# A change to a kernel

A Trainium2 kernel in raw Bass for eight cores. Each change is traced through the code before it is run; then its result is given, and at the end why.

## The inputs

From the reference program:

~~~python
D_MODEL = 1024
BATCH = 4
SEQ = 4096
DEPTH = 1
ATTN_HEADS = 4
ATTN_HEAD_DIM = 64
ATTN_WIDTH = ATTN_HEADS * 2 * ATTN_HEAD_DIM
CONV_WIDTH = D_MODEL // 2
CONV_K = 3
Q_BLOCK = 128
NORM_EPS = 1e-6
LAMBDA_PARAM_STD = 0.1
IN_SPLITS = (
    ATTN_WIDTH,
    ATTN_WIDTH,
    ATTN_WIDTH,
    ATTN_WIDTH,
    CONV_WIDTH,
    CONV_WIDTH,
    CONV_WIDTH,
    CONV_WIDTH,
    D_MODEL,
    D_MODEL,
)
IN_COLS = sum(IN_SPLITS)
kernel_name = "hybrid_diffattn_shortconv_gated_merge"
def setup_inputs(seed: int = 0) -> dict:
    key = jax.random.key(seed)
    ks = jax.random.split(key, 16)
    f32 = jnp.float32
    nrm = lambda k, shape, s: jax.random.normal(k, shape, f32) * s
    return {
        "x": nrm(ks[0], (BATCH, SEQ, D_MODEL), 1.0),
        "w_in": nrm(ks[1], (DEPTH, D_MODEL, IN_COLS), D_MODEL ** -0.5),
        "lambda_q1": nrm(ks[2], (DEPTH, ATTN_HEAD_DIM), LAMBDA_PARAM_STD),
        "lambda_k1": nrm(ks[3], (DEPTH, ATTN_HEAD_DIM), LAMBDA_PARAM_STD),
        "lambda_q2": nrm(ks[4], (DEPTH, ATTN_HEAD_DIM), LAMBDA_PARAM_STD),
        "lambda_k2": nrm(ks[5], (DEPTH, ATTN_HEAD_DIM), LAMBDA_PARAM_STD),
        "subln_gain": 1.0 + nrm(ks[6], (DEPTH, 2 * ATTN_HEAD_DIM), 0.02),
        "conv_w": nrm(ks[7], (DEPTH, CONV_K, CONV_WIDTH), CONV_K ** -0.5),
        "w_attn_o": nrm(ks[8], (DEPTH, ATTN_WIDTH, D_MODEL), ATTN_WIDTH ** -0.5),
        "w_conv_o": nrm(ks[9], (DEPTH, CONV_WIDTH, D_MODEL), CONV_WIDTH ** -0.5),
        "b_merge": nrm(ks[10], (DEPTH, 2 * D_MODEL), 0.01),
        "w_out": nrm(ks[11], (DEPTH, D_MODEL, D_MODEL), D_MODEL ** -0.5),
        "g_pre": 1.0 + nrm(ks[12], (DEPTH, D_MODEL), 0.02),
        "g_post": 1.0 + nrm(ks[13], (DEPTH, D_MODEL), 0.02),
    }
~~~

## The kernel

This version passes the check below. Parts that the changes do not touch are left out, as marked.

~~~python
import contextlib
import math
import ml_dtypes
import numpy as np
import concourse.bass as bass
import concourse.mybir as mybir
from concourse.bass_utils import run_bass_kernel_spmd
F32 = mybir.dt.float32
BF16 = mybir.dt.bfloat16
AF = mybir.ActivationFunctionType
ALU = mybir.AluOpType
D = 1024
KC = 8
NT = 4096
NOWN = 2048
NB = 16
EPS = 1e-6
LAM_INIT = 0.8 - 0.6 * math.exp(-0.3 * 0)
SLOPES = [2.0 ** (-8.0 * (i + 1) / 4) for i in range(4)]
NPT = 4
NZ = 2
NR = 6
NX = 10
NOS = 4
FIRST = 4
VECTOR_SUMS = 2
PIECE_KDS = ((0,), (1,))
Z_AHEAD = 0
PACE = 0.05
BACKLOG = 3.5
AHEAD_MAX = 0.5
CONV_LAG = 1
TAP_RANK = 5
JOIN_LEAD = 0.35
KQ_QUOTA = 1.0
BLOCKS = []
for t_ in range(4):
    BLOCKS += [(0, 4 * t_ + d_) for d_ in range(4)] + [(1, 4 * t_ + d_) for d_ in range(4)]
BLOCKS.append((2, 0))
NBLK = len(BLOCKS)
STAT = [[0], [1], [2], [3]] + [[n, n + 1] for n in range(4, NBLK - 1, 2)] + [[NBLK - 1]]
STAT_OF = {n: k for k, blocks in enumerate(STAT) for n in blocks}
NSTAT = len(STAT)
SPREAD = {3: [4], 4: [5], 5: [6], 6: [7, 8], 7: [9, 10], **{k: [k + 3] for k in range(8, NSTAT - 3)}}
NORM = {3: [4], 4: [5], 5: [6], 6: [7, 8], **{k: [k + 2] for k in range(7, NSTAT - 2)}}
REST = {3: [5], 4: [6], 5: [7, 8], 6: [9, 10], **{k: [k + 4] for k in range(7, NSTAT - 4)}}
def group_units(s):
    def full(j):
        return [(j, [(qb, qb) for qb in range(4)], False)]
    def diag(dl, place=None):
        return [(4 * s + dl, [(qb, qb if place is None else place) for qb in range(dl, 4)], True)]
    ds = [diag(1) + diag(3, 0), diag(2), diag(0)]
    if s == 0:
        return [ds[2], ds[0], ds[1]]
    gu = []
    for k in range(4):
        gu += [full(j) for j in range(k * s, (k + 1) * s)] + ds[k:k + 1]
    return gu
GROUPS = [(s, h) for one, two in ((3, 0), (2, 1)) for h in range(4) for s in (one, two)]
S_ORDER = [3, 0, 2, 1]
UNITS = []
# ... lines 62 to 64 left out
NU = len(UNITS)
NG = len(GROUPS)
PIECES = [(n, kds) for n in range(NU) for kds in PIECE_KDS]
PIECES_OF = [[p for p, (n, _) in enumerate(PIECES) if n == u] for u in range(NU)]
MASKED = [n for n in range(NU) if any(dg for _, _, dg in UNITS[n][3])]
def ncols(n):
    return sum(len(cols) for _, cols, _ in UNITS[n][3])
# ... lines 72 to 87 left out
def av_list(n, kds, masked):
    _, s, h, segs, first, _ = UNITS[n]
    order = []
    for j, cols, dg in segs:
        for k, (qb, cb) in enumerate(cols):
            if (dg and k == 0) == masked:
                order += [(kd, m, qb, cb, j) for kd in kds for m in range(2)]
    if first:
        order.sort(key=lambda x: (2 if x[1] == 0 else 0) + (x[2] == 3) * (1 if x[1] else -1))
    elif h:
        order.sort(key=lambda x: (x[0], x[1]))
    return order
# ... lines 100 to 117 left out
def late_tiles(early):
    out = []
    for h in range(1, 4):
        out += [("k", 1, 3, h)] + [("k", 0, t, h) for t in range(4)] + [("q", 0, t, h) for t in S_ORDER]
    return [x for x in out if x not in early]
KQ_STEPS = key_query_steps()
KQ_EARLY = [x for step in KQ_STEPS for x in step]
KQ_LATE = late_tiles(KQ_EARLY)
KQ_RING = {("k", 2): 0, ("q", 2): 1, ("k", 3): 2, ("q", 3): 3}
CONV_W = 4
MERGE_W = 20
SIDE_STEPS = {"kq": 8, "z": 8, "tr": 1, "halo": 2, "cc": 8, "cx": 8, "cb": 8, "zc": 8}
SIDE_MM = {"kq": 0.2155, "z": 0.228, "tr": 0.24, "halo": 0.22, "cc": 0.2155, "cx": 0.2155, "cb": 0.2155, "zc": 0.2155}
NSIDE = len(KQ_LATE) + NG + NG - 1 + 4 + 4 * 16
# ... lines 132 to 136 left out
    def did(eng, item, cost):
        order[eng].append(item)
        clock[eng] += cost
        end[item] = clock[eng] + lag[eng]
    def when(*items):
        t = 0.0
        for it in items:
            if it not in end:
                return None
            t = max(t, end[it])
        return t
# ... lines 148 to 172 left out
    def av_of_unit(n):
        out = [("av", p) for p in PIECES_OF[n]]
        return out + ([("avm", n)] if n in MASKED else [])
    def av_of_group(g):
        return av_of_unit([n for n in range(NU) if UNITS[n][0] == g][-1])
# ... lines 178 to 258 left out
                def rank(c):
                    kind = c[2][0]
                    if kind == "qk":
                        return 0
                    if kind in ("side", "open"):
                        if nx["av"] == len(PIECES):
                            return 1
                        return 1 if ahead < PACE and slack < BACKLOG else 4
                    if kind == "avm":
                        return 2
                    return 3
# ... lines 270 to 506 left out
def tanh_slot(x):
    return 2 + x[1] % 2 if x[0] == "z" else x[2] % 2
class Once:
    def __init__(self, engine):
        self.engine = engine
        self.seen = {}
    def wait_ge(self, sem, value):
        if self.seen.get(id(sem), 0) < value:
            self.seen[id(sem)] = value
            self.engine.wait_ge(sem, value)
def build_program():
    nc = bass.Bass("TRN2", target_bir_lowering=False)
    def din(name, shape, dt=F32):
        return nc.dram_tensor(name, list(shape), dt, kind="ExternalInput").ap()
# ... lines 521 to 537 left out
    out_own = nc.dram_tensor("out_own", [NOWN, D], F32, kind="ExternalOutput").ap()
# ... lines 539 to 557 left out
    with contextlib.ExitStack() as st:
        K = 1024
        ARENA_BYTES = 212736
        arena = st.enter_context(nc.sbuf_tensor("arena", [128, ARENA_BYTES // 2], BF16))
        psum = st.enter_context(nc.psum_tensor("psum", [128, 8, 512], F32))
        def reg(off, nbytes, dt):
            assert off + nbytes <= ARENA_BYTES, (off, nbytes)
            a = arena[:, off // 2:(off + nbytes) // 2]
            return a.bitcast(F32) if dt == F32 else a
        def bank(b):
            return psum[:, b, :]
        def bank_bf16(b):
            return psum[:, b, :].bitcast(BF16)
        o = 0
        def take(n):
            nonlocal o
            r = o
            o += (n + 63) // 64 * 64
            return r
# ... lines 577 to 599 left out
        V = reg(v_off, 33280, BF16).rearrange("p (j h e) -> p j h e", j=32, h=4)
        kt_off = take(32 * K)
        KT = [reg(kt_off + h * 8 * K, 8 * K, BF16) for h in range(4)]
        qt_off = take(16 * K)
        QT = [reg(qt_off + h * 4 * K, 4 * K, BF16) for h in range(4)]
# ... lines 605 to 612 left out
        PT = [reg(a, 4 * K, BF16).rearrange("p (a q) -> p a q", a=4) for a in (pt_off, pt_off + 4 * K, pt_off + 8 * K, spare_off)[:NPT]]
        late_ring = [take(2 * K), take(2 * K)]
        r0 = o
# ... lines 616 to 622 left out
        squares = [reg(qt_off + (2 + i) * 4 * K, 4 * K, F32) for i in range(2)]
        sums = [reg(r0 + (13 + i) * K, K, F32) for i in range(2)]
        roots = [reg(r0 + (15 + i) * K, K, F32) for i in range(2)]
        rms = [reg(r0 + (17 + i) * K, K, F32) for i in range(2)]
        sum_hi, sum_lo = [[reg(take(512), 512, BF16) for _ in range(2)] for _ in range(2)]
        lam_t = reg(r0 + 19 * K + 512, 512, F32)
        assert o <= ARENA_BYTES, o
        o = r0
        ring = [reg(a, 2 * K, BF16).rearrange("p (a b) -> p a b", a=KC) for a in [take(2 * K) for _ in range(4)] + late_ring]
        wz_off = take(8 * K)
# ... lines 633 to 651 left out
        S_EPSD = small[:, 0:1]
# ... lines 653 to 656 left out
        S_NLAM = small[:, 8:9]
        S_NEGH = small[:, 12:16]
        S_R = [small[:, 16 + 8 * i:24 + 8 * i] for i in range(2)]
        S_L = [small[:, 32 + 8 * i:40 + 8 * i] for i in range(2)]
        S_LL = [small[:, 48 + 8 * i:56 + 8 * i] for i in range(2)]
        S_SS = [small[:, 64 + 4 * i:68 + 4 * i] for i in range(2)]
        S_MS = [small[:, 72 + 4 * i:76 + 4 * i] for i in range(2)]
        S_RS = [small[:, 80 + 4 * i:84 + 4 * i] for i in range(2)]
# ... lines 665 to 667 left out
        def sem(name):
            return st.enter_context(nc.semaphore("s_" + name))
        d_x = [sem(f"x_landed{b}") for b in range(NX)]
        d_gcol = sem("gain_landed")
        d_fsc = sem("fsc_landed")
        d_wv = [sem(f"wv_landed{q}") for q in range(4)]
# ... lines 674 to 682 left out
        d_last = [sem(f"last_stored{b}") for b in range(2)]
        s_eps = sem("eps_set")
        s_onesb = sem("ones_set")
        s_square = sem("block_squared")
        s_level = sem("square_sums_halved")
        s_sum = sem("square_sums")
        s_vsum = sem("square_sums_by_vector")
        s_hi = sem("sums_rounded")
        s_lo = sem("sums_rest")
        s_sqmm = sem("sums_spread")
        s_root = sem("sums_root")
# ... lines 694 to 739 left out
        H = 16 * NBLK
        n_tanh = len(tanh_tiles)
        def x_source(n):
            kd, i = BLOCKS[n]
            return x_halo if kd == 2 else x_turn[kd * 16 + i]
        def tokens_of(n):
            return 32 if BLOCKS[n][0] == 2 else 128
        def normed(n):
            return KC * (STAT_OF[n] + 1)
        def wait_sums(queue, n):
            if n < VECTOR_SUMS:
                queue.wait_ge(s_vsum, n + 1)
            else:
                queue.wait_ge(s_sum, n - VECTOR_SUMS + 1)
        def x_landed(n):
            return 16 * (n // NX + 1)
        def kq_dst(what, kd, t, h):
            if what == "k":
                c0 = (kd * 4 + t) * 512
                return KT[h][:, c0:c0 + 512]
            return QT[h][:, t * 512:(t + 1) * 512]
        def oacc(m, qb):
            bk, k = (4 + m, qb) if qb < 3 else (6, m)
            return bank(bk)[:, k * 130:k * 130 + 130], bk
        def ring_landed(w):
            return 16 * (w // NR + 1)
        OUT = [4 * t + d for t in S_ORDER for d in range(4)]
        NM = KC * 4
        LAST_TURN = S_ORDER.index(GROUPS[NG - 1][0])
        def partner_keys_used(t):
            return max(k for k, x in enumerate(KQ_EARLY) if x[0] == "k" and x[1:3] == (1, t)) + 1
        def sync_program(engine):
            sp = Once(engine)
            def x_load(n):
                if n >= NX:
                    sp.wait_ge(s_normed, normed(n - NX))
                w = KC * tokens_of(n)
                engine.dma_start(out=xr[:, n % NX, :, :].rearrange("p a b -> p (a b)")[:, 0:w], in_=x_source(n)).then_inc(d_x[n % NX], 16)
            x_load(0)
            engine.dma_start(out=gcol, in_=gpre_d).then_inc(d_gcol, 16)
            engine.dma_start(out=fsc, in_=fsc_d).then_inc(d_fsc, 16)
            x_load(1)
            x_load(2)
            sp.wait_ge(d_wv[0], 16)
            x_load(3)
            sp.wait_ge(d_wv[2], 16)
            for n in range(4, NX):
                x_load(n)
# ... lines 788 to 798 left out
            def residual(n):
                if n < NB:
                    if n >= NOS:
                        sp.wait_ge(s_oadd, n - NOS + 1)
                    engine.dma_start(out=xres[n % NOS], in_=x_perm[OUT[n] * 128:(OUT[n] + 1) * 128, :]).then_inc(d_xres[n % NOS], 16)
# ... lines 804 to 817 left out
            sp.wait_ge(d_last[1], 16)
        def tensor_program(engine):
            pe = Once(engine)
            def sums_spread(k):
                w = sum(tokens_of(n) for n in STAT[k])
                pe.wait_ge(s_onesb, 1)
                pe.wait_ge(s_hi, k + 1)
                pe.wait_ge(s_lo, k + 1)
                if k >= 2:
                    pe.wait_ge(s_root, k - 1)
                engine.matmul(bank(k % 2)[:, 0:w], lhsT=onesb, rhs=sum_hi[k % 2][:, 0:w], start=True, stop=False)
                engine.matmul(bank(k % 2)[:, 0:w], lhsT=onesb, rhs=sum_lo[k % 2][:, 0:w], start=False, stop=True).then_inc(s_sqmm, 1)
            def block_ready(n):
                pe.wait_ge(s_normed, normed(n))
            def value_bank(n):
                return 2 + n if n < FIRST else 2 + n % 2
            def values(n, steps=range(KC)):
                kd, i = BLOCKS[n]
                block_ready(n)
                if n >= FIRST:
                    pe.wait_ge(s_v, n - 1)
                for kc in steps:
                    pe.wait_ge(d_wv[kc // 2], 16)
                    h = hTo[:, kc, i * 128:(i + 1) * 128] if kd == 0 else hTp[(i // 4) % 2][:, kc, (i % 4) * 128:(i % 4 + 1) * 128]
                    mm = engine.matmul(bank(value_bank(n)), lhsT=h, rhs=wv[kc // 2][:, kc % 2, :], start=(kc == 0), stop=(kc == KC - 1))
                if kc == KC - 1:
                    mm.then_inc(s_vmm, 1)
            def kq_step(what, kd, t, h, bk, kc):
                if (what, h) in KQ_RING and (what, kd, t, h) in KQ_LATE:
                    w = ring[KQ_RING[what, h]]
                else:
                    w = wk[h] if what == "k" else wq[h]
                rhs = hTo[:, kc, t * 512:(t + 1) * 512] if kd == 0 else hTp[t % 2][:, kc, :]
                return engine.matmul(bank(bk), lhsT=w[:, kc, :], rhs=rhs, start=(kc == 0), stop=(kc == KC - 1))
            sums_spread(0)
            values(0, range(0, 4))
            sums_spread(1)
            values(1, range(0, 4))
            sums_spread(2)
            values(0, range(4, 6))
            values(1, range(4, 6))
            values(2, range(0, 6))
            for n in range(3):
                values(n, range(6, KC))
            sums_spread(3)
            tile = 0
            for n in range(NBLK):
                k = STAT_OF[n]
                if 3 <= n < NBLK - 1:
                    values(n)
                if n == STAT[k][0]:
                    for ahead in SPREAD.get(k, ()):
                        sums_spread(ahead)
                for what, kd, t, h in KQ_STEPS[n]:
                    if tile < 4:
                        pe.wait_ge(s_v, FIRST)
                    if tile >= 4:
                        pe.wait_ge(s_kq, tile - 3)
                    pe.wait_ge((d_wk if what == "k" else d_wq)[h], 16)
                    for b in range(8 * t + 4 * kd, 8 * t + 4 * kd + 4):
                        block_ready(b)
                    for kc in range(KC):
                        mm = kq_step(what, kd, t, h, 4 + tile % 4, kc)
                    mm.then_inc(s_kqmm, 1)
                    tile += 1
            for n in range(NBLK):
# ... lines 884 to 886 left out
            def scores(p):
# ... lines 888 to 892 left out
                for kd in kds:
# ... lines 894 to 898 left out
                    for j, cols, _ in segs:
                        kcol = (kd * 16 + j) * 128
                        q0, c0, w = cols[0][0], cols[0][1], len(cols)
                        for m in range(2):
                            mm = engine.matmul(psum[:, 2 * kd + m, c0 * 128:(c0 + w) * 128], lhsT=KT[h][64 * m:64 * m + 64, kcol:kcol + 128],
                                               rhs=QT[h][64 * m:64 * m + 64, s * 512 + q0 * 128:s * 512 + (q0 + w) * 128],
                                               start=True, stop=True, skip_group_check=True)
                mm.then_inc(s_score, 1)
            opened = {}
            def products(n, kds, masked):
# ... lines 909 to 977 left out
            def side_taken(bk):
                if bk in SIDE_BANK:
                    pe.wait_ge(s_out, max(i for i, b in enumerate(SIDE_BANK) if b == bk) + 1)
            for m in range(NM):
# ... lines 982 to 1004 left out
                for br, half in ((0, gattnT), (1, gconvT)):
# ... lines 1006 to 1017 left out
                    for c in range(4):
                        mm = engine.matmul(bank(b0 + 2 + br), lhsT=ring[(w + 2) % NR][:, 4 * br + c, :], rhs=half[:, c, t * 512:(t + 1) * 512],
                                           start=(c == 0), stop=(c == 3))
                    mm.then_inc(s_branch, 1)
            pe.wait_ge(d_wo, 16)
            for n in range(NB):
# ... lines 1024 to 1031 left out
                for half in range(2):
                    for j in range(KC):
                        mm = engine.matmul(bank(b0 + half), lhsT=yT[:, j, i * 128:(i + 1) * 128], rhs=wo[:, j, half * 512:(half + 1) * 512],
                                           start=(j == 0), stop=(j == KC - 1))
                    mm.then_inc(s_omm, 1)
        def scalar_program(engine):
            act = Once(engine)
            def square(n):
                if n >= NBLK:
                    return
                w = KC * tokens_of(n)
                act.wait_ge(d_x[n % NX], x_landed(n))
                if n >= 2:
                    wait_sums(act, n - 2)
                engine.activation(out=squares[n % 2][:, 0:w], in_=xr[:, n % NX, :, :].rearrange("p a b -> p (a b)")[:, 0:w],
                                  func=AF.Square).then_inc(s_square, 1)
            def round_sums(k):
                w = sum(tokens_of(n) for n in STAT[k])
                wait_sums(act, STAT[k][-1])
                if k >= 2:
                    act.wait_ge(s_sqmm, k - 1)
                engine.copy(out=sum_hi[k % 2][:, 0:w], in_=sums[k % 2][:, 0:w]).then_inc(s_hi, 1)
            def root(k):
                w = sum(tokens_of(n) for n in STAT[k])
                act.wait_ge(s_eps, 1)
                act.wait_ge(s_sqmm, k + 1)
                if k >= 2:
                    act.wait_ge(s_recip, k - 1)
                engine.activation(out=roots[k % 2][:, 0:w], in_=bank(k % 2)[:, 0:w], func=AF.Sqrt, bias=S_EPSD, scale=1.0 / D).then_inc(s_root, 1)
            square(0)
            round_sums(0)
            square(1)
            root(0)
            round_sums(1)
            square(2)
            root(1)
            round_sums(2)
            root(2)
            square(3)
            round_sums(3)
            root(3)
            for n in STAT[4]:
                square(n)
            round_sums(4)
            tile, squared = 0, 6
            for n in range(NBLK):
                k = STAT_OF[n]
                if n == STAT[k][0]:
                    for ahead in SPREAD.get(k, ()):
                        root(ahead)
                while n >= 3 and squared <= min(n + NX, 2 * n + 1, NBLK - 1):
                    square(squared)
                    squared += 1
                if n == STAT[k][-1]:
                    for ahead in REST.get(k, ()):
                        round_sums(ahead)
                if n == NBLK - 4:
                    act.wait_ge(s_lamsum, 2)
                    engine.activation(out=S_E1, in_=S_S1, func=AF.Exp).then_inc(s_lamexp, 1)
                    engine.activation(out=S_E2, in_=S_S2, func=AF.Exp).then_inc(s_lamexp, 1)
                for what, kd, t, h in KQ_STEPS[n]:
                    act.wait_ge(s_kqmm, tile + 1)
                    engine.copy(out=kq_dst(what, kd, t, h), in_=bank(4 + tile % 4)).then_inc(s_kq, 1)
                    tile += 1
            def exponentials(p):
                n = PIECES[p][0]
                act.wait_ge(s_score, p + 1)
                if n >= NPT:
                    act.wait_ge(s_av, unit_rank[n - NPT])
                for a0, a1, c0, c1, bias in exp_calls(p):
                    ins = engine.activation(out=PT[n % NPT][:, a0:a1, c0 * 128:c1 * 128], in_=psum[:, a0:a1, c0 * 128:c1 * 128],
                                            func=AF.Exp, bias=bias, scale=0.125)
                ins.then_inc(s_prob, 1)
            def side_tanh(i):
                x = SIDES[i]
                slot = tanh_slot(x)
                users = [k for k in tanh_tiles if k < i and tanh_slot(SIDES[k]) == slot]
                if users:
                    y = SIDES[users[-1]]
                    if y[0] == "z":
                        act.wait_ge(s_out, users[-1] + 1)
                    else:
                        act.wait_ge(s_cgate, 4 * y[1] + y[2] + 1)
                act.wait_ge(s_full, i + 1)
                engine.activation(out=tt[slot], in_=bank(SIDE_BANK[i]), func=AF.Tanh, scale=0.5).then_inc(s_tanh, 1)
# ... lines 1117 to 1136 left out
            def out_root(n):
                act.wait_ge(s_eps4, 1)
                engine.activation(out=sdf[:, n:n + 1], in_=ssf[:, n:n + 1], func=AF.Sqrt, bias=S_EPSD, scale=1.0 / D).then_inc(s_oroot, 1)
# ... lines 1140 to 1156 left out
            engine.dma_start(out=out_own[i * 128:(i + 1) * 128, 512:1024], in_=ostage[n % NOS][:, 512:1024]).then_inc(d_last[1], 16)
        def vector_program(engine):
            ve = Once(engine)
            def sum_squares(n):
                ve.wait_ge(s_square, n + 1)
                engine.tensor_reduce(out=sums[STAT_OF[n] % 2][:, 0:128], in_=squares[n % 2].rearrange("p (a b) -> p b a", a=KC),
                                     axis=mybir.AxisListType.X, op=ALU.add).then_inc(s_vsum, 1)
            def rest_of_sums(k):
                w = sum(tokens_of(n) for n in STAT[k])
                ve.wait_ge(s_hi, k + 1)
                if k >= 2:
                    ve.wait_ge(s_sqmm, k - 1)
                engine.tensor_tensor(out=sum_lo[k % 2][:, 0:w], in0=sums[k % 2][:, 0:w], in1=sum_hi[k % 2][:, 0:w], op=ALU.subtract).then_inc(s_lo, 1)
            def norm(k):
                w = sum(tokens_of(n) for n in STAT[k])
                nt, n0 = tokens_of(STAT[k][0]), STAT[k][0]
                kd, i = BLOCKS[n0]
                ve.wait_ge(s_root, k + 1)
                engine.reciprocal(out=rms[k % 2][:, 0:w], in_=roots[k % 2][:, 0:w]).then_inc(s_recip, 1)
                ve.wait_ge(s_recip, k + 1)
                ve.wait_ge(d_gcol, 16)
                if kd == 1 and i >= 8:
                    ve.wait_ge(s_kqmm, partner_keys_used(i // 4 - 2))
                    ve.wait_ge(s_vmm, 8 * (i // 4 - 2) + 8)
                for kc in range(KC):
                    if kd == 0:
                        dst = hTo[:, kc, i * 128:i * 128 + w]
                    elif kd == 1:
                        dst = hTp[(i // 4) % 2][:, kc, (i % 4) * 128:(i % 4) * 128 + w]
                    else:
                        dst = hTh[:, kc, :]
                    if kd == 2:
                        src = xr[:, n0 % NX, :, :].rearrange("p a b -> p (a b)")[:, kc * 32:kc * 32 + 32]
                    else:
                        src = xr[:, n0 % NX:n0 % NX + len(STAT[k]), kc, :]
                        dst = dst.rearrange("p (a b) -> p a b", b=128)
                    in1 = rms[k % 2][:, 0:w] if kd == 2 else rms[k % 2][:, 0:w].rearrange("p (a b) -> p a b", b=128)
                    engine.scalar_tensor_tensor(out=dst, in0=src, scalar=gcol[:, kc:kc + 1], in1=in1, op0=ALU.mult,
                                                op1=ALU.mult).then_inc(s_normed, 1)
            def store_values(n):
                kd, i = BLOCKS[n]
                ve.wait_ge(d_fsc, 16)
                ve.wait_ge(s_vmm, n + 1)
                fb = fsc[:, kd * 4:kd * 4 + 4].unsqueeze(2).broadcast_to([128, 4, 128])
                engine.tensor_tensor(out=V[:, kd * 16 + i, :, 0:128], in0=bank(2 + n if n < FIRST else 2 + n % 2).rearrange("p (h e) -> p h e", h=4), in1=fb,
                                     op=ALU.mult).then_inc(s_v, 1)
            sum_squares(0)
            rest_of_sums(0)
            sum_squares(1)
            norm(0)
            rest_of_sums(1)
            norm(1)
            rest_of_sums(2)
            norm(2)
            for n in range(3):
                store_values(n)
            rest_of_sums(3)
            norm(3)
            rest_of_sums(4)
            for n in range(3, NBLK):
                k = STAT_OF[n]
                if n < NBLK - 1:
                    store_values(n)
                if n == STAT[k][0]:
                    for ahead in NORM.get(k, ()):
                        norm(ahead)
                if n == STAT[k][-1]:
                    for ahead in REST.get(k, ()):
                        rest_of_sums(ahead)
                if n == NBLK - 4:
                    ve.wait_ge(d_const, 112)
                    engine.scalar_tensor_tensor(out=lam_t[:, 0:64], in0=lamt[:, 0:64], scalar=1.0, in1=lamt[:, 64:128],
# ... lines 1229 to 1237 left out
                    ve.wait_ge(s_lam, 1)
                    engine.tensor_scalar(out=S_NLAM, in0=S_NLAM, scalar1=float(-LAM_INIT), scalar2=None, op0=ALU.add).then_inc(s_lam, 1)
            ve.wait_ge(s_lam, 2)
            ve.wait_ge(s_scaled, 3)
            def mask_diagonals(n):
                cbs = sorted(cols[0][1] for _, cols, dg in UNITS[n][3] if dg)
                lo, w = cbs[0], len(cbs)
                pt = PT[n % NPT]
                if w == 1:
                    pv, mv = pt[:, :, lo * 128:(lo + 1) * 128], mask
                else:
                    pv = pt[:, :, lo * 128:(lo + w) * 128].rearrange("p a (b q) -> p a b q", b=w)
                    mv = mask.unsqueeze(2).broadcast_to([128, 4, w, 128])
                ve.wait_ge(s_prob, PIECES_OF[n][-1] + 1)
                engine.tensor_tensor(out=pv, in0=pv, in1=mv, op=ALU.min).then_inc(s_mask, 1)
            def take_side(i):
                x = SIDES[i]
# ... lines 1255 to 1261 left out
                elif x[0] == "z":
# ... lines 1263 to 1266 left out
                    engine.scalar_tensor_tensor(out=sz[g % NZ].rearrange("p b n -> p (b n)"), in0=tt[tanh_slot(x)], scalar=1.0, in1=bank(bk),
                                                op0=ALU.add, op1=ALU.mult).then_inc(s_out, 1)
                elif x[0] == "halo":
                    if x[1]:
# ... lines 1271 to 1310 left out
            def conv_gate(q):
                c, t = q // 4, q % 4
                ve.wait_ge(s_out, side_at["zc", c, t] + 1)
                engine.scalar_tensor_tensor(out=gconvT[:, c, S_ORDER[t] * 512:(S_ORDER[t] + 1) * 512], in0=tt[tanh_slot(("zc", c, t))], scalar=1.0, in1=zr[t % 2],
                                            op0=ALU.add, op1=ALU.mult).then_inc(s_cgate, 1)
            def copy_accumulators(g):
                ve.wait_ge(s_av, group_rank[g])
                if g:
                    ve.wait_ge(s_comb, 4 * g)
                engine.tensor_copy(out=raw[:, 1, 0:3, :], in_=bank(5)[:, 0:390].rearrange("p (q e) -> p q e", q=3)).then_inc(s_copyv, 1)
                engine.tensor_copy(out=raw[:, :, 3, :], in_=bank(6)[:, 0:260].rearrange("p (m e) -> p m e", m=2)).then_inc(s_copyv, 1)
            def map_weights(g):
                ob = g % 2
                L, R, LL = S_L[ob], S_R[ob], S_LL[ob]
# ... lines 1325 to 1335 left out
            def combine(g, qb):
                ob = g % 2
                ve.wait_ge(s_lsum, 3 * g + 3)
                engine.scalar_tensor_tensor(out=oraw[ob][:, qb, :], in0=raw[:, 1, qb, 0:128], scalar=S_LL[ob][:, qb:qb + 1],
                                            in1=raw[:, 0, qb, 0:128], op0=ALU.mult, op1=ALU.add).then_inc(s_comb, 1)
            def head_squares(g, qb):
                ob = g % 2
                ve.wait_ge(s_comb, 4 * g + qb + 1)
                ve.wait_ge(s_sq, 4 * g + qb)
                engine.scalar_tensor_tensor(out=att_t[:, 128:256], in0=oraw[ob][:, qb, :], scalar=S_R[ob][:, qb:qb + 1], in1=oraw[ob][:, qb, :],
                                            op0=ALU.mult, op1=ALU.mult, accum_out=S_SS[ob][:, qb:qb + 1]).then_inc(s_sq, 1)
            def head_mean(g):
                ob = g % 2
                ve.wait_ge(s_sq, 4 * g + 4)
                engine.tensor_tensor(out=S_MS[ob], in0=S_SS[ob], in1=S_R[ob][:, 0:4], op=ALU.mult).then_inc(s_ms, 1)
                ve.wait_ge(s_ms, 2 * g + 1)
                engine.tensor_scalar(out=S_MS[ob], in0=S_MS[ob], scalar1=1.0 / 128, scalar2=EPS, op0=ALU.mult, op1=ALU.add).then_inc(s_ms, 1)
            def head_gate(g, qb):
                ob = g % 2
                ve.wait_ge(s_rs, 2 * g + 2)
                ve.wait_ge(s_zgain, g + 1)
                if g >= 2:
                    ve.wait_ge(s_out, side_at["tr", g - 2] + 1)
                engine.scalar_tensor_tensor(out=gat[ob][:, qb, :], in0=oraw[ob][:, qb, :], scalar=S_RS[ob][:, qb:qb + 1],
                                            in1=sz[g % NZ][:, qb, :], op0=ALU.mult, op1=ALU.mult).then_inc(s_gate, 1)
            def z_gain(g):
                ve.wait_ge(s_out, side_at["z", g] + 1)
                gv = gainb.unsqueeze(1).broadcast_to([128, 4, 128])
                engine.tensor_tensor(out=sz[g % NZ], in0=sz[g % NZ], in1=gv, op=ALU.mult).then_inc(s_zgain, 1)
# ... lines 1365 to 1387 left out
            for m in range(NM):
# ... lines 1389 to 1393 left out
                for br in range(2):
# ... lines 1395 to 1397 left out
                    engine.scalar_tensor_tensor(out=tmp[u], in0=tmp[u], scalar=1.0, in1=bank(4 * (m % 2) + 2 + br),
                                                op0=ALU.add, op1=ALU.mult).then_inc(s_mprod, 1)
            ve.wait_ge(d_gpost, 16)
            for n in range(NB - 1):
# ... lines 1402 to 1409 left out
                if n == NB - 2:
                    ve.wait_ge(s_oscale, n + 1)
                    ve.wait_ge(s_oadd, n)
                    ve.wait_ge(d_xres[b], 16 * (n // NOS + 1))
                    engine.tensor_tensor(out=ostage[b], in0=ostage[b], in1=xres[b], op=ALU.add).then_inc(s_oadd, 1)
            n = NB - 1
            b, b0 = n % NOS, 2 * (n % 4)
            ve.wait_ge(d_out[b], 16 * (n // NOS))
            for half in range(2):
                cols = slice(half * 512, half * 512 + 512)
                ve.wait_ge(s_osq, n + half + 1)
                engine.tensor_tensor(out=ostage[b][:, cols], in0=bank(b0 + half), in1=gpost[:, cols], op=ALU.mult).then_inc(s_tail, 1)
            engine.tensor_tensor(out=ssf[:, n:n + 1], in0=ssf[:, n:n + 1], in1=ssf[:, n + 1:n + 2], op=ALU.add).then_inc(s_tail, 1)
            ve.wait_ge(s_oroot, n + 1)
            engine.reciprocal(out=rsf[:, n:n + 1], in_=sdf[:, n:n + 1]).then_inc(s_orecip, 1)
# ... lines 1425 to 1427 left out
            for half in range(2):
                cols = slice(half * 512, half * 512 + 512)
                engine.scalar_tensor_tensor(out=ostage[b][:, cols], in0=ostage[b][:, cols], scalar=rsf[:, n:n + 1], in1=xres[b][:, cols],
                                            op0=ALU.mult, op1=ALU.add).then_inc(s_tail, 1)
        def gpsimd_program(engine):
            po = Once(engine)
            engine.memset(S_EPSD, EPS).then_inc(s_eps, 1)
            engine.memset(S_NEGH, -0.5).then_inc(s_eps, 1)
            engine.memset(onesb, 1.0).then_inc(s_onesb, 1)
            for q in range(4):
                engine.dma_start(out=wv[q], in_=w_wide[0][:, q * 1024:(q + 1) * 1024].rearrange("p (a b) -> p a b", a=2)).then_inc(d_wv[q], 16)
            def halve_squares(n):
                w = tokens_of(n)
                sq = squares[n % 2]
                k = STAT_OF[n]
                c0 = 128 * (n - STAT[k][0])
                n0 = n - VECTOR_SUMS
                po.wait_ge(s_square, n + 1)
                engine.tensor_tensor(out=sq[:, 0:4 * w], in0=sq[:, 0:4 * w], in1=sq[:, 4 * w:8 * w], op=ALU.add).then_inc(s_level, 1)
                po.wait_ge(s_level, 2 * n0 + 1)
                engine.tensor_tensor(out=sq[:, 0:2 * w], in0=sq[:, 0:2 * w], in1=sq[:, 2 * w:4 * w], op=ALU.add).then_inc(s_level, 1)
                po.wait_ge(s_level, 2 * n0 + 2)
                if k >= 2:
                    po.wait_ge(s_lo, k - 1)
                engine.tensor_tensor(out=sums[k % 2][:, c0:c0 + w], in0=sq[:, 0:w], in1=sq[:, w:2 * w], op=ALU.add).then_inc(s_sum, 1)
            def key_weight(h):
                engine.dma_start(out=wk[h], in_=w_chunk[4 + h].rearrange("p (a b) -> p a b", a=KC)).then_inc(d_wk[h], 16)
            def query_weight(h):
                engine.dma_start(out=wq[h], in_=w_chunk[h].rearrange("p (a b) -> p a b", a=KC)).then_inc(d_wq[h], 16)
            for n in range(VECTOR_SUMS, NBLK):
                if 2 <= n < 6:
                    key_weight(n - 2)
                elif 6 <= n < 8:
                    query_weight(n - 6)
                halve_squares(n)
                if n == 12:
                    po.wait_ge(d_const, 112)
                    for kd in range(2):
                        engine.tensor_copy(out=V[:, kd * 16:kd * 16 + 16, :, 128:130],
                                           in_=fone[:, kd * 8:kd * 8 + 8].rearrange("p (h e) -> p h e", h=4).unsqueeze(1).broadcast_to(
                                               [128, 16, 4, 2])).then_inc(s_ones, 1)
            po.wait_ge(s_normed, KC * NSTAT)
            engine.dma_start(out=wz, in_=w_wide[1].rearrange("p (a b) -> p a b", a=KC)).then_inc(d_wz, 16)
            def weight(w):
                src = w_order[w]
                src = w_y[src[1]] if isinstance(src, tuple) else w_chunk[src]
                engine.dma_start(out=ring[w % NR], in_=src.rearrange("p (a b) -> p a b", a=KC)).then_inc(d_ring[w % NR], 16)
            for w in range(4):
                weight(w)
            po.wait_ge(s_vmm, 2 * NB)
            for w in range(4, 6):
                weight(w)
            for item in order["pool"]:
                if item[0] == "halo_in":
                    q = item[1]
                    c, t = q // 4, q % 4
                    po.wait_ge(s_out, side_at["halo", c] + 1)
                    if q >= 2:
                        po.wait_ge(s_tap, 3 * (q - 2) + 3)
                    engine.tensor_copy(out=prod[t % 2][:, :, 0:2], in_=hpair[:, 4 * S_ORDER[t]:4 * S_ORDER[t] + 4, :]).then_inc(s_halo, 1)
                elif item[0] == "rs":
                    g = item[1]
                    ob = g % 2
                    po.wait_ge(s_ms, 2 * g + 2)
                    if g >= 2:
                        po.wait_ge(s_gate, 4 * (g - 2) + 4)
                    engine.tensor_tensor(out=S_RS[ob], in0=S_MS[ob], in1=S_NEGH, op=ALU.pow).then_inc(s_rs, 1)
                    po.wait_ge(s_rs, 2 * g + 1)
                    engine.tensor_tensor(out=S_RS[ob], in0=S_RS[ob], in1=S_R[ob][:, 0:4], op=ALU.mult).then_inc(s_rs, 1)
                else:
                    w = item[1]
                    if w - NR < CONV_W:
                        last_tile = [i for i, x in enumerate(SIDES) if x[0] == "kq" and KQ_RING.get((x[1], x[4])) == w - NR][-1]
                        po.wait_ge(s_full, last_tile + 1)
                    else:
                        c, k = (w - NR - CONV_W) // 4, (w - NR) % 4
                        po.wait_ge(s_full, side_at[("cc", "cx", "cb", "zc")[k], c, 3] + 1)
                    weight(w)
            po.wait_ge(s_av, len(av_rank))
# ... lines 1507 to 1525 left out
            def _(engine):
                sync_program(engine)
            @block.scalar
            def _(engine):
                scalar_program(engine)
            @block.tensor
            def _(engine):
                tensor_program(engine)
            @block.vector
            def _(engine):
                vector_program(engine)
            @block.gpsimd
            def _(engine):
                gpsimd_program(engine)
    return nc
_NC_CACHE = {}
def _get_program():
    if "nc" not in _NC_CACHE:
        _NC_CACHE["nc"] = build_program()
    return _NC_CACHE["nc"]
def out_positions(c):
    b, r = c // 2, c % 2
    own = np.concatenate([np.arange(128) + 128 * (2 * i + r) for i in range(NB)])
    return b, own
# ... lines 1550 to 1607 left out
~~~

## The check

Each version is built for the chip and then run in the instruction-level simulator with its race detector on. The run must end, and the outputs must be finite and agree with the reference within bounds. A version can fail by a data race, a semaphore race, a deadlock, NaN or inf, wrong values, a read of memory that it has not written, or a refusal by the build. The simulator fills memory that was never written with NaN and refuses most reads of bytes that still belong to an earlier tile.

## Change 1, to the kernel above

~~~diff
--- before.py
+++ after.py
@@ -23,7 +23,8 @@
 NX = 10
 NOS = 4
 FIRST = 4
-VECTOR_SUMS = 2
+FULL = 4
+SINGLE = 8
 PIECE_KDS = ((0,), (1,))
 Z_AHEAD = 0
 PACE = 0.05
@@ -38,12 +39,19 @@
     BLOCKS += [(0, 4 * t_ + d_) for d_ in range(4)] + [(1, 4 * t_ + d_) for d_ in range(4)]
 BLOCKS.append((2, 0))
 NBLK = len(BLOCKS)
-STAT = [[0], [1], [2], [3]] + [[n, n + 1] for n in range(4, NBLK - 1, 2)] + [[NBLK - 1]]
+STAT = [[n] for n in range(SINGLE)] + [[n, n + 1] for n in range(SINGLE, NBLK - 1, 2)] + [[NBLK - 1]]
 STAT_OF = {n: k for k, blocks in enumerate(STAT) for n in blocks}
 NSTAT = len(STAT)
-SPREAD = {3: [4], 4: [5], 5: [6], 6: [7, 8], 7: [9, 10], **{k: [k + 3] for k in range(8, NSTAT - 3)}}
-NORM = {3: [4], 4: [5], 5: [6], 6: [7, 8], **{k: [k + 2] for k in range(7, NSTAT - 2)}}
-REST = {3: [5], 4: [6], 5: [7, 8], 6: [9, 10], **{k: [k + 4] for k in range(7, NSTAT - 4)}}
+def groups_to(n, lead, step):
+    return STAT_OF[min(n + min(lead, 1 + (n - FIRST + 1) // step), NBLK - 1)]
+def norm_to(n):
+    return groups_to(n, 5, 3)
+def spread_to(n):
+    return groups_to(n, 7, 2)
+def rest_to(n):
+    return spread_to(min(n + 1, NBLK - 1))
+def square_to(n):
+    return STAT[rest_to(min(n + 1, NBLK - 1))][-1]
 def group_units(s):
     def full(j):
         return [(j, [(qb, qb) for qb in range(4)], False)]
@@ -626,6 +634,7 @@
         rms = [reg(r0 + (17 + i) * K, K, F32) for i in range(2)]
         sum_hi, sum_lo = [[reg(take(512), 512, BF16) for _ in range(2)] for _ in range(2)]
         lam_t = reg(r0 + 19 * K + 512, 512, F32)
+        onesf = reg(r0 + 19 * K, 512, F32)
         assert o <= ARENA_BYTES, o
         o = r0
         ring = [reg(a, 2 * K, BF16).rearrange("p (a b) -> p a b", a=KC) for a in [take(2 * K) for _ in range(4)] + late_ring]
@@ -683,10 +692,10 @@
         d_last = [sem(f"last_stored{b}") for b in range(2)]
         s_eps = sem("eps_set")
         s_onesb = sem("ones_set")
+        s_onesf = sem("wide_ones_set")
         s_square = sem("block_squared")
         s_level = sem("square_sums_halved")
         s_sum = sem("square_sums")
-        s_vsum = sem("square_sums_by_vector")
         s_hi = sem("sums_rounded")
         s_lo = sem("sums_rest")
         s_sqmm = sem("sums_spread")
@@ -747,10 +756,10 @@
         def normed(n):
             return KC * (STAT_OF[n] + 1)
         def wait_sums(queue, n):
-            if n < VECTOR_SUMS:
-                queue.wait_ge(s_vsum, n + 1)
+            if n < FULL:
+                queue.wait_ge(s_sqmm, n + 1)
             else:
-                queue.wait_ge(s_sum, n - VECTOR_SUMS + 1)
+                queue.wait_ge(s_sum, n - FULL + 1)
         def x_landed(n):
             return 16 * (n // NX + 1)
         def kq_dst(what, kd, t, h):
@@ -818,11 +827,20 @@
             sp.wait_ge(d_last[1], 16)
         def tensor_program(engine):
             pe = Once(engine)
+            def sums_of_block(n):
+                pe.wait_ge(s_onesf, 1)
+                pe.wait_ge(s_square, n + 1)
+                if n >= 2:
+                    pe.wait_ge(s_root, n - 1)
+                for kc in range(KC):
+                    mm = engine.matmul(bank(n % 2)[:, 0:128], lhsT=onesf, rhs=squares[n % 2][:, kc * 128:(kc + 1) * 128],
+                                       start=(kc == 0), stop=(kc == KC - 1))
+                mm.then_inc(s_sqmm, 1)
             def sums_spread(k):
                 w = sum(tokens_of(n) for n in STAT[k])
                 pe.wait_ge(s_onesb, 1)
-                pe.wait_ge(s_hi, k + 1)
-                pe.wait_ge(s_lo, k + 1)
+                pe.wait_ge(s_hi, k - FULL + 1)
+                pe.wait_ge(s_lo, k - FULL + 1)
                 if k >= 2:
                     pe.wait_ge(s_root, k - 1)
                 engine.matmul(bank(k % 2)[:, 0:w], lhsT=onesb, rhs=sum_hi[k % 2][:, 0:w], start=True, stop=False)
@@ -849,25 +867,24 @@
                     w = wk[h] if what == "k" else wq[h]
                 rhs = hTo[:, kc, t * 512:(t + 1) * 512] if kd == 0 else hTp[t % 2][:, kc, :]
                 return engine.matmul(bank(bk), lhsT=w[:, kc, :], rhs=rhs, start=(kc == 0), stop=(kc == KC - 1))
-            sums_spread(0)
+            sums_of_block(0)
+            sums_of_block(1)
             values(0, range(0, 4))
-            sums_spread(1)
+            sums_of_block(2)
             values(1, range(0, 4))
-            sums_spread(2)
             values(0, range(4, 6))
             values(1, range(4, 6))
             values(2, range(0, 6))
             for n in range(3):
                 values(n, range(6, KC))
-            sums_spread(3)
-            tile = 0
-            for n in range(NBLK):
-                k = STAT_OF[n]
-                if 3 <= n < NBLK - 1:
+            sums_of_block(3)
+            tile, spread = 0, FULL
+            for n in range(3, NBLK):
+                if n < NBLK - 1:
                     values(n)
-                if n == STAT[k][0]:
-                    for ahead in SPREAD.get(k, ()):
-                        sums_spread(ahead)
+                while spread <= spread_to(n):
+                    sums_spread(spread)
+                    spread += 1
                 for what, kd, t, h in KQ_STEPS[n]:
                     if tile < 4:
                         pe.wait_ge(s_v, FIRST)
@@ -1048,8 +1065,7 @@
             def round_sums(k):
                 w = sum(tokens_of(n) for n in STAT[k])
                 wait_sums(act, STAT[k][-1])
-                if k >= 2:
-                    act.wait_ge(s_sqmm, k - 1)
+                act.wait_ge(s_sqmm, k - 1)
                 engine.copy(out=sum_hi[k % 2][:, 0:w], in_=sums[k % 2][:, 0:w]).then_inc(s_hi, 1)
             def root(k):
                 w = sum(tokens_of(n) for n in STAT[k])
@@ -1059,32 +1075,26 @@
                     act.wait_ge(s_recip, k - 1)
                 engine.activation(out=roots[k % 2][:, 0:w], in_=bank(k % 2)[:, 0:w], func=AF.Sqrt, bias=S_EPSD, scale=1.0 / D).then_inc(s_root, 1)
             square(0)
-            round_sums(0)
             square(1)
             root(0)
-            round_sums(1)
             square(2)
             root(1)
-            round_sums(2)
             root(2)
             square(3)
-            round_sums(3)
             root(3)
-            for n in STAT[4]:
-                square(n)
+            square(4)
             round_sums(4)
-            tile, squared = 0, 6
-            for n in range(NBLK):
-                k = STAT_OF[n]
-                if n == STAT[k][0]:
-                    for ahead in SPREAD.get(k, ()):
-                        root(ahead)
-                while n >= 3 and squared <= min(n + NX, 2 * n + 1, NBLK - 1):
+            tile, squared, rounded, rooted = 0, 5, 5, 4
+            for n in range(3, NBLK):
+                while rooted <= spread_to(n):
+                    root(rooted)
+                    rooted += 1
+                while rounded <= rest_to(n):
+                    round_sums(rounded)
+                    rounded += 1
+                while squared <= square_to(n):
                     square(squared)
                     squared += 1
-                if n == STAT[k][-1]:
-                    for ahead in REST.get(k, ()):
-                        round_sums(ahead)
                 if n == NBLK - 4:
                     act.wait_ge(s_lamsum, 2)
                     engine.activation(out=S_E1, in_=S_S1, func=AF.Exp).then_inc(s_lamexp, 1)
@@ -1157,15 +1167,10 @@
             engine.dma_start(out=out_own[i * 128:(i + 1) * 128, 512:1024], in_=ostage[n % NOS][:, 512:1024]).then_inc(d_last[1], 16)
         def vector_program(engine):
             ve = Once(engine)
-            def sum_squares(n):
-                ve.wait_ge(s_square, n + 1)
-                engine.tensor_reduce(out=sums[STAT_OF[n] % 2][:, 0:128], in_=squares[n % 2].rearrange("p (a b) -> p b a", a=KC),
-                                     axis=mybir.AxisListType.X, op=ALU.add).then_inc(s_vsum, 1)
             def rest_of_sums(k):
                 w = sum(tokens_of(n) for n in STAT[k])
-                ve.wait_ge(s_hi, k + 1)
-                if k >= 2:
-                    ve.wait_ge(s_sqmm, k - 1)
+                ve.wait_ge(s_hi, k - FULL + 1)
+                ve.wait_ge(s_sqmm, k - 1)
                 engine.tensor_tensor(out=sum_lo[k % 2][:, 0:w], in0=sums[k % 2][:, 0:w], in1=sum_hi[k % 2][:, 0:w], op=ALU.subtract).then_inc(s_lo, 1)
             def norm(k):
                 w = sum(tokens_of(n) for n in STAT[k])
@@ -1200,29 +1205,22 @@
                 fb = fsc[:, kd * 4:kd * 4 + 4].unsqueeze(2).broadcast_to([128, 4, 128])
                 engine.tensor_tensor(out=V[:, kd * 16 + i, :, 0:128], in0=bank(2 + n if n < FIRST else 2 + n % 2).rearrange("p (h e) -> p h e", h=4), in1=fb,
                                      op=ALU.mult).then_inc(s_v, 1)
-            sum_squares(0)
-            rest_of_sums(0)
-            sum_squares(1)
-            norm(0)
-            rest_of_sums(1)
-            norm(1)
-            rest_of_sums(2)
-            norm(2)
+            for k in range(3):
+                norm(k)
             for n in range(3):
                 store_values(n)
-            rest_of_sums(3)
             norm(3)
             rest_of_sums(4)
+            made, rest = 4, 5
             for n in range(3, NBLK):
-                k = STAT_OF[n]
                 if n < NBLK - 1:
                     store_values(n)
-                if n == STAT[k][0]:
-                    for ahead in NORM.get(k, ()):
-                        norm(ahead)
-                if n == STAT[k][-1]:
-                    for ahead in REST.get(k, ()):
-                        rest_of_sums(ahead)
+                while made <= norm_to(n):
+                    norm(made)
+                    made += 1
+                while rest <= rest_to(n):
+                    rest_of_sums(rest)
+                    rest += 1
                 if n == NBLK - 4:
                     ve.wait_ge(d_const, 112)
                     engine.scalar_tensor_tensor(out=lam_t[:, 0:64], in0=lamt[:, 0:64], scalar=1.0, in1=lamt[:, 64:128],
@@ -1433,7 +1431,9 @@
             po = Once(engine)
             engine.memset(S_EPSD, EPS).then_inc(s_eps, 1)
             engine.memset(S_NEGH, -0.5).then_inc(s_eps, 1)
+            engine.memset(onesf, 1.0).then_inc(s_onesf, 1)
             engine.memset(onesb, 1.0).then_inc(s_onesb, 1)
+            po.wait_ge(d_x[0], 16)
             for q in range(4):
                 engine.dma_start(out=wv[q], in_=w_wide[0][:, q * 1024:(q + 1) * 1024].rearrange("p (a b) -> p a b", a=2)).then_inc(d_wv[q], 16)
             def halve_squares(n):
@@ -1441,23 +1441,24 @@
                 sq = squares[n % 2]
                 k = STAT_OF[n]
                 c0 = 128 * (n - STAT[k][0])
-                n0 = n - VECTOR_SUMS
+                n0 = n - FULL
                 po.wait_ge(s_square, n + 1)
                 engine.tensor_tensor(out=sq[:, 0:4 * w], in0=sq[:, 0:4 * w], in1=sq[:, 4 * w:8 * w], op=ALU.add).then_inc(s_level, 1)
                 po.wait_ge(s_level, 2 * n0 + 1)
                 engine.tensor_tensor(out=sq[:, 0:2 * w], in0=sq[:, 0:2 * w], in1=sq[:, 2 * w:4 * w], op=ALU.add).then_inc(s_level, 1)
                 po.wait_ge(s_level, 2 * n0 + 2)
-                if k >= 2:
-                    po.wait_ge(s_lo, k - 1)
+                if k >= FULL + 2:
+                    po.wait_ge(s_lo, k - FULL - 1)
                 engine.tensor_tensor(out=sums[k % 2][:, c0:c0 + w], in0=sq[:, 0:w], in1=sq[:, w:2 * w], op=ALU.add).then_inc(s_sum, 1)
             def key_weight(h):
                 engine.dma_start(out=wk[h], in_=w_chunk[4 + h].rearrange("p (a b) -> p a b", a=KC)).then_inc(d_wk[h], 16)
             def query_weight(h):
                 engine.dma_start(out=wq[h], in_=w_chunk[h].rearrange("p (a b) -> p a b", a=KC)).then_inc(d_wq[h], 16)
-            for n in range(VECTOR_SUMS, NBLK):
-                if 2 <= n < 6:
-                    key_weight(n - 2)
-                elif 6 <= n < 8:
+            for h in range(4):
+                po.wait_ge(d_wv[h], 16)
+                key_weight(h)
+            for n in range(FULL, NBLK):
+                if 6 <= n < 8:
                     query_weight(n - 6)
                 halve_squares(n)
                 if n == 12:
~~~

### Trace

**Step 1. Hunks in order.**
- Constants: `VECTOR_SUMS` goes, `FULL = 4` and `SINGLE = 8` come.
- `STAT` becomes eight single groups, then pairs, then `[32]`. The tables `SPREAD`, `NORM`, `REST` become `norm_to`, `spread_to`, `rest_to`, `square_to`.
- `onesf` at `r0 + 19 * K`, 512 bytes, fp32; semaphore `s_onesf` added, `s_vsum` removed.
- `wait_sums`: blocks 0 to 3 wait on `s_sqmm`, later ones on `s_sum`.
- Tensor queue: `sums_of_block` (banks 0 and 1) replaces `sums_spread` for groups 0 to 3; `s_hi`/`s_lo` counts shift by `FULL`; the loop starts at 3.
- Scalar queue: no `round_sums` for 0 to 3, the prologue squares block 4 only, and the loop has three while loops over `rooted`, `rounded`, `squared`.
- Vector queue: `sum_squares` removed, `made` and `rest` loops added.
- GpSimd: memset of `onesf`, a wait on `d_x[0]`, key weights moved forward, `halve_squares` from block 4, counts shifted.

**Step 2. Groups and the new functions by hand.** `STAT_OF[n] = n` for n < 8; `[8,9]` is 8, `[30,31]` is 19, `[32]` is 20, so NSTAT = 21. With FIRST = 4:
- `spread_to(3)`: 3 + min(7, 1 + 0//2) = 4, group 4. `spread_to(4)`: 4 + 1 + 1//2 = 5, group 5. `spread_to(5)`: 5 + 2 = 7. `spread_to(6)`: 8. `spread_to(15)`: 22, group 15. `spread_to(31)`: group 20.
- `rest_to(3) = spread_to(4) = 5`; `rest_to(4) = 7`; `rest_to(5) = 8`.
- `square_to(3) = STAT[rest_to(4)][-1] = 7`; `square_to(4)` = block 9.
- `norm_to(3) = 4`, `norm_to(4) = 5`, `norm_to(6) = 8`, `norm_to(15)` = group 14.

The last trips saturate at group 20 and block 32, so every group is covered.

**Step 3. Is `onesf` legal and written first?** It is 128 fp32 columns by 128 partitions, and `squares[n % 2][:, kc * 128:(kc + 1) * 128]` is fp32 too. The output is 128 fp32 columns, 512 bytes, inside one bank. The write is `engine.memset(onesf, 1.0).then_inc(s_onesf, 1)`, and the tensor queue has `pe.wait_ge(s_onesf, 1)`. It ends exactly where `lam_t` begins (19K + 512). What else lies at 19K is in left-out lines, so a clash there cannot be ruled on.

**Step 4. Banks 0 and 1.** `sums_of_block(2)` waits `s_root >= 1`, meaning root(0) has read bank 0. Block 3 waits `s_root >= 2`. `sums_spread(4)` waits `s_root >= 3`, root(2). The interleaved value groups open in banks 2 to 4, so their `first_mm` does not clear bits in banks 0 and 1; the Trainium skill's PSUM page limits that clearing to one bank. `s_sqmm` reads k + 1 after group k throughout. This closes.

**Step 5. Do dropped loop trips 0 to 2 lose key or query tiles?** `key_query_steps` is left out. In the passing code a tile there would wait `pe.wait_ge(s_v, FIRST)`, 4 stored blocks, while `values(3)` came later on the same queue. That would have hung, so those trips were empty. Closed.

**Step 6. Shifted counts.** `s_hi` and `s_lo` reach 1 at group 4, and `k - FULL + 1` gives 1. `halve_squares` for k = 6 waits `s_lo >= 1`, which is group 4, the earlier user of `sums[0]`. `s_level` starts at n0 = 0 for block 4. `s_sum` is n - 3 after block n, matching `n - FULL + 1`. For reuse of `sum_hi[0]`, group 6 waits `s_sqmm >= 5`, which is spread 4. All agree.

**Step 7. The GpSimd wait on `d_x[0]`.** Can x_load(10) meet it instead? That load waits for norm(0), which follows square(0), which itself waits for `d_x[0] >= 16`. The first load always supplies 16. It is issued with no wait ahead of it, so no cycle starts here.

**Step 8. Prologue progress.** Scalar: square 0, square 1, root 0 (`s_sqmm` 1), square 2, root 1, root 2, square 3, root 3 (`s_sqmm` 4), square 4 (`wait_sums(2)`, `s_sqmm` 3). At this point `s_square` = 5. GpSimd runs `halve_squares(4)` on `s_square >= 5` and brings `s_sum` to 1. `round_sums(4)` waits `s_sum >= 1` and passes, giving `s_hi` = 1. Vector runs norm 0 to 2, stores 0 to 2, norm 3, then `rest_of_sums(4)`, giving `s_lo` = 1. The tensor queue runs `values(3)` and `sums_spread(4)`, so `s_sqmm` = 5. No block so far.

**Step 9. Scalar loop, first trip, n = 3.** State: `squared, rounded, rooted` = 5, 5, 4.
- `while rooted <= spread_to(n)`: 4 <= 4, root(4) needs `s_sqmm >= 5` and `s_recip >= 3`; it goes.
- `while rounded <= rest_to(n)`: 5 <= 5, so `round_sums(5)` is issued. Its first wait is `wait_sums(act, STAT[k][-1])`, block 5, which becomes `queue.wait_ge(s_sum, n - FULL + 1)`, that is `s_sum >= 2`.
- `while squared <= square_to(n)`: 5 <= 7, square(5) is issued, but only after the previous loop on this queue.

Who brings `s_sum` to 2? Only `halve_squares(5)`, whose first wait is `po.wait_ge(s_square, n + 1)`, 6. The only increment of `s_square` is in `square`, on the scalar queue, and the count is 5. Square(5) stands behind the wait on `s_sum`. Scalar waits for GpSimd and GpSimd waits for scalar.

**Step 10. Is another square(5) available?** The removed prologue was `for n in STAT[4]: square(n)` with STAT[4] = [4, 5], squaring both. The new `square(4)` does one, and `squared` starts at 5, consistent with that. `square_to` keeps the squares one trip ahead of the rounds from n = 4 on: block 7 is squared in trip 3 and rounded in trip 4. Trip 3 itself has no earlier trip to provide block 5. `Once` only drops waits already satisfied, and `s_sum` was seen at 1, so the wait for 2 is issued. The cycle holds on every schedule.

**Step 11. How the others stop.** Vector finishes `norm(4)` if reached, then `rest_of_sums(5)` waits `s_hi >= 2`, which never comes. The tensor queue stops at `values(5)` (group 5 never normed) or at `sums_spread(5)`. Sync stops before `d_last`. Nothing releases scalar.

**Step 12. Other places, briefly.** Later squares need slots: square(17) at n = 9 waits for the load after norm(7), which comes in vector trip 6. `norm(14)`, now in vector trip 15, waits for partner keys whose steps are left out, so it stays open. Neither is reached before the cycle.

**Step 13. Weighing.** The cycle of step 9 is certain and is met in the first loop trip, before any output is stored. The unseen bytes at `r0 + 19 * K` and the partner-key timing are only possible faults. The forecast is a hang: scalar in `round_sums(5)` on `s_sum >= 2`, GpSimd in `halve_squares(5)` on `s_square >= 6`.

Verdict before the run: it deadlocks (chance of passing: 3 in 100).

### Result

The version deadlocked.

~~~text
DeadlockException: Deadlock detected!
simulate(): machine quiescent with 5 timeline(s) still parked — deadlock:
  Core 0: ACT waits for PL, PL waits for ACT.
  Core 0: ACT is stuck at I-192 (EventSemaphore, just before kernel.py:1069): s_square_sums (Sem149) is 1 and must be >= 2. PL I-10030 (TensorTensor, kernel.py:1452) would add 1, but comes 5 instructions after I-10025, where PL is stuck; 27 more instructions would add to it.
  Core 0: PL is stuck at I-10025 (EventSemaphore, just before kernel.py:1446): s_block_squared (Sem147) is 5 and must be >= 6. ACT I-195 (Activation, kernel.py:1063) would add 1, but comes 3 instructions after I-192, where ACT is stuck; 27 more instructions would add to it.
  Core 0: SP is stuck at I-77 (EventSemaphore, just before kernel.py:786): s_columns_normed (Sem155) is 40 and must be >= 48. DVE I-8251 (TensorScalarPtr, kernel.py:1199) would add 1, but comes 8 instructions after I-8243, where DVE is stuck; 127 more instructions would add to it.
  Core 0: DVE is stuck at I-8243 (EventSemaphore, just before kernel.py:1174): s_sums_rounded (Sem150) is 1 and must be >= 2. ACT I-193 (TensorCopy, kernel.py:1069) would add 1, but comes 1 instruction after I-192, where ACT is stuck; 15 more instructions would add to it.
  Core 0: PE is stuck at I-1750 (EventSemaphore, just before kernel.py:846): s_sums_rounded (Sem150) is 1 and must be >= 2. ACT I-193 (TensorCopy, kernel.py:1069) would add 1, but comes 1 instruction after I-192, where ACT is stuck; 15 more instructions would add to it.
~~~

## Trying a fix

Step 9 found this: ACT parks in `round_sums(5)` with `s_square_sums` at 1 of 2, and PL in `halve_squares(5)` with `s_block_squared` at 5 of 6. The prologue must square block 5 before that round, as the removed `STAT[4]` loop did, with `squared` starting at 6.

~~~diff
--- before.py
+++ after.py
@@ -1084,6 +1084,7 @@
             root(3)
             square(4)
+            square(5)
             round_sums(4)
-            tile, squared, rounded, rooted = 0, 5, 5, 4
+            tile, squared, rounded, rooted = 0, 6, 5, 4
             for n in range(3, NBLK):
                 while rooted <= spread_to(n):
~~~

`square(5)` needs `s_sqmm >= 4`, which `root(3)` has already awaited. GpSimd can then bring `s_sum` to 2 before `round_sums(5)`, and trip 3 squares blocks 6 and 7 for the rounds of trip 4. Later trips keep that lead, so no count shifts. Two risks that the hang hid remain: `norm(14)` in vector trip 15 waits for partner keys whose steps are left out, and bytes near `onesf` may be shared. Passing is the likelier outcome. Chance of passing: 77 in 100.

The patched version passed the check.

The run confirms the missing square: both queues pass, and neither `norm(14)` nor the bytes near `onesf` stopped the simulator; the patched version was not run on a chip. The patch cures the fault. Its wait for `s_sqmm >= 4` is met already, since `root(3)` has awaited it. `square(5)` also waits for `d_x[5] >= 16`, which the try did not name; that wait may hold ACT until `x_load(5)` lands, but it closes no cycle, since that load waits only for `d_wv[0]` and `d_wv[2]`, whose loads GpSimd issues once `d_x[0]` has landed. `square(5)` now stands ahead of `round_sums(4)` and `root(4)`, neither of which needs it. No other printed place needs mending.

## Why change 1 failed

A queue cannot pass an unmet wait. If the increment that the wait depends on stands behind it on the same queue, even by way of another engine, neither ever happens. The code and the message give this rule. Before the change, the prologue squared both blocks of `STAT[4]`, and the loop placed its squares ahead of its `round_sums` calls. A chip would hang too (not run): the Trainium skill's page on debugging hangs lists an unsatisfiable set of semaphore waits as a cause.

The trace in hindsight. The forecast was right. Steps 9 and 10 decided it.

One false alternative, in step 11: the tensor queue stops "at `values(5)` (group 5 never normed)". `spread_to(4)` is 5, so `sums_spread(5)` comes in trip 4, before `values(5)`; the message has PE waiting for `s_sums_rounded` >= 2. The "if reached" for `norm(4)` is settled: 40 is 5 groups of 8.

Steps 3 and 12 left the bytes at `r0 + 19 * K` and the partner keys open on left-out lines. The failing result settles neither. The patched version keeps both and passes, so in the simulator neither stops it.

To carry over. When fixed prologue calls and tables become catch-up loops on one queue, check in every trip, the first included, that no wait's producer chain needs an instruction further down that queue.
